# A change to a kernel

A Trainium2 kernel in raw Bass. Each change is traced through the code before it is run; then its result is given, and at the end why.

## The inputs

From the reference program:

~~~python
D_MODEL = 1024
BATCH = 1
SEQ = 512
DEPTH = 1
GRID_W = 64
CTX_LEN = 256
N_MIXERS = 4
EPS = 1e-6
N_MOD = 6
FNET_GROUPS = 4
FNET_GROUP_DIM = D_MODEL // FNET_GROUPS
NA_HEADS = 16
NA_HEAD_DIM = D_MODEL // NA_HEADS
NA_WIN_ROWS = 8
NA_WIN_COLS = 16
SG_CHUNK = 128
SG_GROUPS = 4
SG_DIM = D_MODEL
SG_GROUP_DIM = SG_DIM // SG_GROUPS
ATT_HEADS = 16
ATT_KV_HEADS = 4
ATT_GROUP = ATT_HEADS // ATT_KV_HEADS
ATT_HEAD_DIM = D_MODEL // ATT_HEADS
ATT_Q_BLOCK = 128
ROPE_THETA = 10000.0
FFN_DIM = 2816
FFN_CONV = 3
MIX_WIDTH = D_MODEL
RWKV_WIDTH = MIX_WIDTH // 2
POOL_WIDTH = MIX_WIDTH - RWKV_WIDTH
HEAD_SIZE = 64
N_HEADS = RWKV_WIDTH // HEAD_SIZE
D_DECAY_LORA = max(32, int(round(1.8 * RWKV_WIDTH ** 0.5 / 32)) * 32)
D_AAA_LORA = max(32, int(round(1.8 * RWKV_WIDTH ** 0.5 / 32)) * 32)
D_GATE_LORA = max(32, int(round(0.6 * RWKV_WIDTH ** 0.8 / 32)) * 32)
POOL_WINDOWS = (2, 4, 8, 16)
N_POOL_GROUPS = len(POOL_WINDOWS)
RWKV_COLS = sum(SPLIT_SIZES[:6])
def setup_inputs(seed=0):
    out = dict(first_inputs(seed))
    for name, value in second_inputs(seed + 1).items():
        if name != "x":
            out[name + "_2"] = value
    return out
def setup_inputs(seed=0):
    import zlib
    import numpy as np
    out = dict(_drawn_inputs(seed))
    spreads = {}
    factors = {'b_mod': 4.217,
     'g_norm_mix': 8.0,
     'g_norm_ffn': 7.515,
     'b_ffn_conv': 38.191,
     'w_lora_up_2': 7.835,
     'a0_2': 4.908,
     'ln_b_2': 8.0,
     'k_k_2': 3.08}
    for name, (base, spread) in spreads.items():
        noise = np.random.default_rng([zlib.crc32(name.encode()), seed]).standard_normal(out[name].shape)
        drawn = base * np.exp(spread * noise) if base else spread * noise
        out[name] = jnp.asarray(drawn.astype(out[name].dtype))
    for name, factor in factors.items():
        out[name] = (out[name] * factor).astype(out[name].dtype)
    return out
~~~

## The kernel

This version passes the check below. Parts that the changes do not touch are left out, as marked.

~~~python
from contextlib import ExitStack
import numpy as np
import concourse.bass as bass
from concourse import mybir
P = 128
T = 512
D = 1024
KT = D // P
F = 2816
FT = F // P
TT_ = T // P
FG = 256
NCOS = T // 2 + 2
NSIN = T // 2
NF = NCOS + NSIN
RW = 512
HS = 64
PAIRS = RW // P
CH = 64
NCH = T // CH
NCP = NCH // 2
EPS = 1e-6
GN_EPS = 64e-5
L2_EPS = 1e-12
KAPPA = float(np.exp(-0.5))
WINDOWS = (2, 4, 8, 16)
PADW = 16
LEVELS = (1, 2, 4, 8, 16, 32)
IN_STARTS_RW = [1536, 1600] + [s + P * p for p in range(PAIRS) for s in (512, 0, 1024)]
IN_STARTS = IN_STARTS_RW + [1696 + P * g for g in range(len(WINDOWS))]
U_DFT = 0
U_FNET = 1
# ... lines 33 to 36 left out
U_IN = U_DN1 + FT
U_OUT = U_IN + len(IN_STARTS)
U_UP2 = U_OUT + KT
U_DN2 = U_UP2 + 2 * FT
NU = U_DN2 + FT
RING = 4
AHEAD = 3
VEC = {}
NVEC = 0
# ... lines 46 to 51 left out
NCONST = 3 * P + len(WINDOWS) * PADW
NMASK = 4 * P + len(LEVELS) * P + P
INVERT = range(2, len(LEVELS) + 1)
LAST = len(LEVELS)
def fnet_bank(m):
    return 6 if m == 0 else (m - 1) % 4
class Buffers:
    def __init__(self, bank, MB, MK, planes, TT, T, U, X, AA, BT, KT, VT, MT, GH, S, RP, y, ysq, OV, sd):
        self.bank, self.MB, self.MK, self.planes, self.TT, self.T = bank, MB, MK, planes, TT, T
        self.U, self.X, self.AA, self.BT, self.KT, self.VT = U, X, AA, BT, KT, VT
        self.MT, self.GH, self.S, self.RP, self.y, self.ysq, self.OV, self.sd = MT, GH, S, RP, y, ysq, OV, sd
def _per_level(inner, outer):
    return [x.format(n=n) for n in INVERT for x in inner + (outer if n < LAST else [])]
PE_STEPS = (["tA", "tB", "tK", "tV"] + [f"L{i}" for i in range(NCP)] + [f"K{i}" for i in range(NCP)] + ["t1a", "t1b"]
# ... lines 66 to 68 left out
VE_STEPS = (["tB"] + [f"L{i}" for i in range(NCP)] + [f"K{i}" for i in range(NCP)] + ["D1a", "D1b", "t1b"]
            + _per_level(["D{n}a", "D{n}b"], ["t{n}b"])
            + ["GHb", "RP", "MTa", "MTb", "Na", "Nb"] + [f"S{c}" for c in range(1, NCH - 1)]
            + ["Y", "yc", "yn", "out"])
AC_STEPS = (["planes", "tA", "tK", "tV", "t1a"] + _per_level(["U{n}a", "U{n}b"], ["t{n}a"])
            + ["AV", "GHa", "OV", "sq", "sd", "affine"])
PO_STEPS = ["zero"] + [f"X{n}" for n in INVERT]
def at(steps, pair, name):
    return pair // 2 * len(steps) + steps.index(name) + 1
LAG = 14
def in_turns(pair_program, closing):
    def lane(q):
        for p in range(q, PAIRS, 2):
            yield from pair_program(p)
    even, odd, after_even = lane(0), lane(1), closing()
    for _ in range(LAG):
        next(even)
    for _ in even:
        next(odd)
    for _ in odd:
        next(after_even, None)
    for _ in after_even:
        pass
def build(nc, a_vec, a_const, a_mask, a_x, a_xt, a_cs, a_wmod, a_w, a_lora, a_pool, out):
    f32, f32r = mybir.dt.float32, mybir.dt.float32r
    ACT = mybir.ActivationFunctionType
    ALU = mybir.AluOpType
    MUL, ADD, SUB, MAX = ALU.mult, ALU.add, ALU.subtract, ALU.max
    with ExitStack() as ctx:
        lo_edge = (nc.sbuf_base + 63) // 64 * 64
        place = [lo_edge]
        def reserve(n_floats):
            o = place[0]
            place[0] += (4 * n_floats + 31) // 32 * 32
            return o
        def view(name, shape, offset, dt=f32):
            return nc.alloc_sbuf_tensor_at(name, shape, dt, offset=offset)
        def fresh(name, shape, dt=f32):
            return view(name, shape, reserve(int(np.prod(shape[1:]))), dt)
        raw = fresh("raw", [P, RING, D])
        o_whi, o_wlo = reserve(RING * D), reserve(RING * D)
# ... lines 110 to 112 left out
        o_act = reserve(2 * KT * T)
        act_hi = view("act_hi", [P, KT, T], o_act, f32r)
        act_lo = view("act_lo", [P, KT, T], o_act + 4 * KT * T, f32r)
        o_hid = reserve(2 * FT * T)
        hid_hi = view("hid_hi", [P, FT * T], o_hid, f32r)
        hid_lo = view("hid_lo", [P, FT * T], o_hid + 4 * FT * T, f32r)
        o_misc = reserve(3 * D)
        o_acc = reserve(D)
        sumsq = fresh("sumsq", [P, T])
        o_rstd = reserve(T)
        rstd = view("rstd", [P, T], o_rstd)
# ... lines 124 to 128 left out
        ident, ones, bones = const[:, 0:P], const[:, P:2 * P], const[:, 2 * P:3 * P]
        inv_count = const[:, 3 * P:]
# ... lines 131 to 133 left out
        def v(name, i=0, n=1):
            return vec[:, VEC[name] + i:VEC[name] + i + n]
        def mod(which, m):
            return mods[:, which * KT + m:which * KT + m + 1]
# ... lines 138 to 155 left out
        o_tb = o_misc + 4 * 4 * T
        def tiles(name, first, n=1):
            return view(name, [P, n, T], o_hid + 4 * T * first)
        rA, rR, rB, rK = (tiles(n, 4 * i, 4) for i, n in enumerate(("rA", "rR", "rB", "rK")))
        rV, rBonus, rG = tiles("rV", 16, 4), tiles("rBonus", 20, 4), tiles("rG", 24, 4)
        pooled = tiles("pooled", 28, 4)
        pk, sg, ag, cs, iv, nr, sq = (tiles(n, 32 + i) for i, n in enumerate(("pk", "sg", "ag", "cs", "iv", "nr", "sqk")))
        wa, gx, scan_mask = tiles("wa", 39), tiles("gx", 40), tiles("scan_mask", 41)
        pads = view("pads", [P, 2, T + 4], o_misc + 4 * T)
        diff = view("diff", [P, T], o_misc)
        lora = view("lora", [P, 2, RW], o_acc)
        g_lora = view("g_lora", [P, RW], o_tb)
        w_pool = view("w_pool", [P, len(WINDOWS), P], o_tb + 4 * T)
        pool_a = view("pool_a", [P, PADW + T], o_misc)
        pool_b = view("pool_b", [P, PADW + T], o_hid + 4 * T * 42)
        pool_c = view("pool_c", [P, PADW + T], o_hid + 4 * T * 32)
        pchunk = fresh("pchunk", [P, PAIRS, NCH])
        assert place[0] <= nc.sbuf_usable_end, (place[0], nc.sbuf_usable_end)
        act_out = view("act_out", [P, KT, T], o_act)
        def half_set(n, **places):
            def w(name, shape):
                return view(f"{name}{n}", shape, places[name])
            return Buffers(
                MB=w("MB", [P, NCP, 4, P]), MK=w("MK", [P, NCP, 4, P]), planes=w("planes", [P, NCP, 4, P]), TT=w("TT", [P, NCP, 2, P]),
                T=w("T", [P, NCP, 2, P]), U=w("U", [P, NCP, 2, P]), X=w("X", [P, NCP, 2, P]), AA=w("AA", [P, NCP, 2, P]),
                BT=w("BT", [P, T]), KT=w("KT", [P, T]), VT=w("VT", [P, T]),
                MT=view(f"MT{n}", [P, NCH, P], places["planes"]), GH=view(f"GH{n}", [P, 2, 2 * NCP, HS], places["planes"] + 8 * T),
                S=view(f"S{n}", [P, NCH, P], places["U"]), RP=view(f"RP{n}", [P, T], places["X"]),
                y=view(f"y{n}", [P, T], places["T"]), ysq=view(f"ysq{n}", [P, T], places["T"] + 4 * T),
                OV=view(f"OV{n}", [P, T], places["AA"]), sd=view(f"sd{n}", [P, T], places["AA"] + 4 * T), bank=4 * n)
        t4 = 4 * T
        sets = [half_set(0, MB=o_act, MK=o_act + 4 * t4, planes=o_act + 8 * t4, TT=o_hid + 32 * t4, T=o_hid + 34 * t4, U=o_hid + 36 * t4,
                         X=o_hid + 38 * t4, AA=o_hid + 40 * t4, BT=o_act + 12 * t4, KT=o_act + 13 * t4, VT=o_act + 14 * t4),
                half_set(1, MB=o_whi, MK=o_whi + 4 * t4, planes=o_wlo, TT=o_wlo + 6 * t4, T=o_wlo + 4 * t4, U=o_hid + 42 * t4,
                         X=o_misc, AA=o_misc + 2 * t4, BT=o_misc + 4 * t4, KT=o_act + 15 * t4, VT=o_rstd)]
        mask4 = sumsq
        mask_lv = view("mask_lv", [P, len(LEVELS) + 1, P], o_acc)
        mask_bd = mask_lv[:, len(LEVELS), :]
        ps = ctx.enter_context(nc.psum_tensor("ps", [P, 8, T], f32))
        sems = {}
        def sem(name):
            if name not in sems:
                sems[name] = ctx.enter_context(nc.semaphore(name))
            return sems[name]
# ... lines 200 to 205 left out
        tensor_step, vector_step, scalar_step, pool_step = ([sem(f"{e}_step{i}") for i in range(2)] for e in ("tensor", "vector", "scalar", "pool"))
        v_chain, a_chain = sem("v_chain"), sem("a_chain")
        block = ctx.enter_context(nc.Block())
        def step_waits(eng, p):
            def on(sems_, steps):
                return lambda name: eng.wait_ge(sems_[p % 2], at(steps, p, name))
            return on(tensor_step, PE_STEPS), on(vector_step, VE_STEPS), on(scalar_step, AC_STEPS), on(pool_step, PO_STEPS)
        def ffn_sems(s):
            return {n: sem(f"f{s}_{n}") for n in ("gate_read", "act_in", "silu", "val_read", "hid", "hid_hi", "hid_lo", "c1", "c2",
                                                  "down_tile", "x_new", "nx_hi", "nx_sq", "nx_lo", "nx_sum", "stat", "sd", "rstd")}
        @block.sync
        def _(sp):
            sp.dma_start(vec[:, :], a_vec).then_inc(sem("loaded_vec"), 16)
            for t in range(TT_):
                sp.dma_start(x_tok[:, t, :], a_x[t * P:(t + 1) * P, :]).then_inc(sem(f"loaded_x{t}"), 16)
            sp.dma_start(cs_raw[:, :, :], a_cs).then_inc(sem("loaded_cs"), 16)
            sp.dma_start(const[:, :], a_const).then_inc(sem("loaded_const"), 16)
            def load_unit(u, slot, turn):
                sp.dma_start(raw[:, slot, :], a_w[u]).then_inc(raw_full[slot], 16)
            def load_wm(i):
                if i >= 3:
                    sp.wait_ge(sem("wm_used"), i - 2)
                sp.dma_start(wm_ring[:, i % 3, :], a_wmod[i]).then_inc(wm_full[i % 3], 16)
            u = 0
            for i in range(6 * KT):
                load_wm(i)
                if i == 3:
                    sp.dma_start(xT[:, :, :], a_xt).then_inc(sem("loaded_xt"), 16)
                if i in (10, 16, 17, 18) or (i > 19 and i % 3 == 0):
                    if u >= RING:
                        sp.wait_ge(lo_done, u - RING + 1)
                    load_unit(u, u % RING, 0)
                    u += 1
            def load_through(first, last):
                n = first
                while n % RING and n < last:
                    sp.wait_ge(lo_done, n - RING + 1)
                    load_unit(n, n % RING, 0)
                    n += 1
                turns = (last - n) // RING
                if turns > 1:
                    with sp.Fori(0, turns) as i:
                        for j in range(RING):
                            sp.wait_ge(lo_done, i * RING + (n + j - RING + 1))
                            sp.dma_start(raw[:, j, :], a_w[bass.ds(i * RING + (n + j), 1)].rearrange("a p n -> p (a n)")).then_inc(raw_full[j], 16)
                    n += turns * RING
                while n < last:
                    sp.wait_ge(lo_done, n - RING + 1)
                    load_unit(n, n % RING, 0)
                    n += 1
            load_through(u, U_UP0 + 8)
            sp.wait_ge(sem("mod_mm"), 6)
            sp.dma_start(lora[:, :, :], a_lora[:, 0:2, :]).then_inc(sem("loaded_lora"), 16)
            sp.dma_start(g_lora[:, :], a_lora[:, 2, :]).then_inc(sem("loaded_lora"), 16)
            sp.dma_start(w_pool[:, :, :], a_pool).then_inc(sem("loaded_lora"), 16)
            load_through(U_UP0 + 8, U_OUT + 2)
            sp.wait_ge(sem("za_read"), PAIRS)
            sp.wait_ge(sem("in_read"), len(IN_STARTS))
            sp.dma_start(mask4[:, :], a_mask[:, 0:4 * P]).then_inc(sem("loaded_masks"), 16)
            sp.dma_start(mask_lv[:, :, :], a_mask[:, 4 * P:].rearrange("p (l t) -> p l t", t=P)).then_inc(sem("loaded_masks"), 16)
            load_through(U_OUT + 2, NU)
            for m in range(KT):
                sp.wait_ge(sem("y_out"), m + 1)
                sp.dma_start(out[m * P:(m + 1) * P, :], act_out[:, m, :]).then_inc(sem("stored"), 16)
            sp.wait_ge(sem("stored"), 16 * KT)
        @block.gpsimd
        def _(pool):
            def low(u, slot):
                pool.wait_ge(hi_done, u + 1)
                nc.gpsimd.tensor_tensor(w_lo[:, slot, :], raw[:, slot, :], w_hi[:, slot, :].bitcast(f32), SUB).then_inc(lo_done, 1)
            def low_through(first, last):
                assert first % RING == 0
                with pool.Fori(0, (last - first) // RING) as i:
                    for j in range(RING):
                        low(i * RING + (first + j), j)
                for u in range(first + (last - first) // RING * RING, last):
                    low(u, u % RING)
            low_through(0, U_OUT)
            u_next = U_OUT
            n_step = [0, 0]
            def pair(p):
                pe_did, ve_did, ac_did, _ = step_waits(pool, p)
                b = sets[p % 2]
                def did(name, ins):
                    n_step[p % 2] += 1
                    assert at(PO_STEPS, p, name) == n_step[p % 2]
                    ins.then_inc(pool_step[p % 2], 1)
                if p >= 2:
                    pool.wait_ge(vector_step[p % 2], at(VE_STEPS, p - 2, "out"))
                else:
                    pool.wait_ge(sem("in_done"), 1)
                if n_step[1 - p % 2]:
                    pool.wait_ge(pool_step[1 - p % 2], n_step[1 - p % 2])
                for h in range(2):
                    other = slice((1 - h) * HS, (2 - h) * HS)
                    for k in (0, 2):
                        ins = nc.gpsimd.memset(b.planes[other, :, k + h, :], 0.0)
                        if (h, k) != (1, 2):
                            n_chain[0] += 1
                            ins.then_inc(sem("pool_chain"), 1)
                            pool.wait_ge(sem("pool_chain"), n_chain[0])
                did("zero", ins)
                yield
                yield
                def joining(n):
                    if n == 2:
                        ve_did(f"L{NCP - 1}")
                    else:
                        pe_did(f"U{n - 1}b")
                    for c in range(NCP):
                        ins = nc.gpsimd.tensor_tensor(b.X[:, c, :, :], b.MB[:, c, 0:2, :], mask_lv[:, n - 1:n, :].to_broadcast([P, 2, P]), MUL)
                        if c < NCP - 1:
                            n_chain[0] += 1
                            ins.then_inc(sem("pool_chain"), 1)
                    did(f"X{n}", ins)
                joining(INVERT[0])
                yield
                for n in INVERT:
                    yield
                    if n < LAST:
                        joining(n + 1)
                        yield
                    yield
                for _ in range(4 + NCH + 4):
                    yield
            def closing():
                nonlocal u_next
                for waits in ((tensor_step, PE_STEPS, "GHb"), (tensor_step, PE_STEPS, f"S{NCH - 2}"), (tensor_step, PE_STEPS, f"S{NCH - 2}"), (vector_step, VE_STEPS, "out")):
                    steps, names, name = waits
                    yield
                    pool.wait_ge(steps[1], at(names, PAIRS - 1, name))
                    low(u_next, u_next % RING)
                    u_next += 1
            n_chain = [0]
            pool.wait_ge(sem("loaded_masks"), 32)
            in_turns(pair, closing)
            while u_next % RING:
# ... lines 343 to 346 left out
        def _(act):
            def after(s, n):
                act.wait_ge(s, n)
            def high(u, slot, turn, first=False):
                act.wait_ge(raw_full[slot], 16 * (turn + 1))
                if not first:
                    act.wait_ge(unit_used, u - RING + 1)
                nc.scalar.activation(w_hi[:, slot, :], raw[:, slot, :], ACT.Copy).then_inc(hi_done, 1)
            def high_n(u):
                if u < NU:
                    high(u, u % RING, u // RING, u < RING)
            n_chain = [0]
            def chain(ins):
                n_chain[0] += 1
                ins.then_inc(a_chain, 1)
                act.wait_ge(a_chain, n_chain[0])
            after(sem("loaded_vec"), 16)
            nc.scalar.activation(c_silu, v("c", 0, KT), ACT.Silu).then_inc(sem("c_silu"), 1)
# ... lines 365 to 368 left out
            after(sem("loaded_cs"), 16)
            nc.scalar.activation(cs_hi, cs_raw[:, :, :].rearrange("p a b -> p (a b)"), ACT.Copy).then_inc(sem("cs_hi"), 1)
            after(sem("x_rstd"), 1)
            for t in range(TT_):
                nc.scalar.activation(xn_hi[:, t * D:(t + 1) * D], x_tok[:, t, :], ACT.Copy, scale=x_ss[:, t:t + 1]).then_inc(sem("xn_hi"), 1)
            after(sem("cs_lo"), 1)
            for m in range(KT):
                b = 2 * (m % 3)
                after(sem("seq_mm"), m + 1)
                nc.scalar.activation(y_raw[:, m, 0:NCOS], ps[:, b, 0:NCOS], ACT.Copy).then_inc(sem("y_raw"), 1)
                nc.scalar.activation(y_raw[:, m, NCOS:NF], ps[:, b + 1, 0:NSIN], ACT.Copy).then_inc(sem("y_raw"), 1)
            for u in range(AHEAD):
# ... lines 381 to 391 left out
            def squares(s_new, s_sq, m, dst, ready=None):
                after(s_new, m + 1)
                if ready is not None:
                    after(*ready)
                nc.scalar.activation(dst, xT[:, m, :], ACT.Square).then_inc(s_sq, 1)
# ... lines 397 to 399 left out
            def root(s_stat, s_sd):
                after(s_stat, 1)
                nc.scalar.activation(rstd[:, :], ps[:, 6, :], ACT.Sqrt, bias=v("eps"), scale=1.0 / D).then_inc(s_sd, 1)
# ... lines 403 to 432 left out
            def b_conv(j):
                return vec[:, bass.ds(VEC["b_conv"] + j, 1)]
            def tap(k, j):
                return vec[:, bass.ds(VEC["conv"] + k * FT + j, 1)]
            def next_input(s, m, g):
                after(s["x_new"], m + 1)
                nc.scalar.activation(act_hi[:, m, :], xT[:, m, :], ACT.Copy, scale=v(g, m)).then_inc(s["nx_hi"], 1)
                nc.scalar.activation(sumsq[:, :] if m == 0 else sq_buf[:, m, :], xT[:, m, :], ACT.Square).then_inc(s["nx_sq"], 1)
# ... lines 441 to 458 left out
            for i in range(len(IN_STARTS)):
# ... lines 460 to 462 left out
                    after(sem("in_read"), 1)
                    nc.scalar.activation(wa[0:32, 0, :], wa[0:32, 0, :], ACT.Tanh).then_inc(sem("wa_ready"), 1)
                if i == 1:
                    after(sem("in_read"), 2)
                    nc.scalar.activation(gx[:, 0, :], gx[:, 0, :], ACT.Sigmoid).then_inc(sem("g_in"), 1)
                if 2 <= i < 2 + 3 * PAIRS and (i - 2) % 3 == 2:
# ... lines 469 to 474 left out
                    after(sem("in_read"), 3 + 3 * p)
# ... lines 476 to 482 left out
                    after(sem("g_mm"), p + 1)
                    nc.scalar.activation(rG[:, p, :], ps[:, 7, :], ACT.Copy).then_inc(sem("g_read"), 1)
            n_step = [0, 0]
            def pair(p):
                pe_did, ve_did, ac_did, po_did = step_waits(act, p)
                b = sets[p % 2]
                def did(name, ins):
                    n_step[p % 2] += 1
                    assert at(AC_STEPS, p, name) == n_step[p % 2], name
                    ins.then_inc(scalar_step[p % 2], 1)
                def copy(name, dst, bank, *pattern, **sizes):
                    pe_did(name)
                    src = ps[:, b.bank + bank, :]
                    did(name, nc.scalar.activation(dst, src.rearrange(*pattern, **sizes) if pattern else src, ACT.Copy))
                def squares_out(name, dst, half, bank):
                    copy(name, dst[:, slice(0, 2) if half == "a" else slice(2, 4), :, :], bank, "q (c h t) -> q c h t", c=2, h=2)
                po_did("zero")
                for k, src in ((0, rA), (2, rR)):
                    for h in range(2):
                        r = slice(h * HS, (h + 1) * HS)
                        ins = nc.scalar.activation(b.planes[r, :, k + h, :], src[r, p, :].rearrange("q (c t) -> q c t", t=P), ACT.Copy)
                        if (k, h) != (2, 1):
                            chain(ins)
                did("planes", ins)
                copy("tA", b.AA[:, :, :, 0:HS], 0, "q (c h k) -> q c h k", c=NCP, h=2)
                copy("tK", b.KT[:, :], 2)
                copy("tV", b.VT[:, :], 3)
                yield
                yield
                squares_out("t1a", b.T, "a", 0)
                yield
                for n in INVERT:
                    squares_out(f"U{n}a", b.U, "a", 2)
                    squares_out(f"U{n}b", b.U, "b", 3)
                    yield
                    yield
                    if n < LAST:
                        squares_out(f"t{n}a", b.T, "a", 2)
                        yield
                copy("AV", b.AA[:, :, :, HS:P], 2, "q (c h k) -> q c h k", c=NCP, h=2)
                yield
                copy("GHa", b.GH[:, :, 0:4, :], 0, "q (s g k) -> q g s k", s=4, g=2)
                yield
                copy("OV", b.OV[:, :], 2)
                yield
                yield
                for _ in range(1, NCH - 1):
                    yield
                yield
                ve_did("yc")
                did("sq", nc.scalar.activation(b.ysq[:, :], b.y[:, :], ACT.Square))
                yield
                pe_did("var")
                did("sd", nc.scalar.activation(b.sd[:, :], ps[:, b.bank + 1, :], ACT.Sqrt, bias=v("gn_eps"), scale=1.0 / HS))
                yield
                ve_did("yn")
                did("affine", nc.scalar.activation(b.y[:, :], b.y[:, :], ACT.Identity, bias=v("ln_b", p), scale=v("ln_w", p)))
                yield
            def mix_hi(p):
                nc.scalar.activation(act_hi[:, p, :], rG[:, p, :], ACT.Copy).then_inc(sem("mix_hi"), 1)
            def closing():
                act.wait_ge(vector_step[0], at(VE_STEPS, PAIRS - 2, "out"))
                mix_hi(0)
                yield
                act.wait_ge(vector_step[1], at(VE_STEPS, PAIRS - 3, "out"))
                mix_hi(1)
                yield
                mix_hi(2)
                yield
                for g in range(len(WINDOWS)):
                    after(sem("pool_mm"), g + 1)
                    nc.scalar.activation(act_hi[:, PAIRS + g, :], ps[:, g, :], ACT.Copy, scale=v("pool_scale", g)).then_inc(sem("pool_hi"), 1)
                    yield
                act.wait_ge(tensor_step[1], at(PE_STEPS, PAIRS - 1, "OV"))
                for u in range(U_OUT, U_OUT + AHEAD):
                    high_n(u)
                    yield
# ... lines 560 to 574 left out
        def _(ve):
            after = ve.wait_ge
            count = {}
            def chain(ins, name=None):
                s = v_chain if name is None else sem(name)
                count[name] = count.get(name, 0) + 1
                ins.then_inc(s, 1)
                ve.wait_ge(s, count[name])
            def tt(o, a, b, op, name=None):
                chain(nc.vector.tensor_tensor(o, a, b, op), name)
            def stt(o, a, s, b, op0, op1, name=None):
                chain(nc.vector.scalar_tensor_tensor(o, a, s, b, op0, op1), name)
            def tsc(o, a, s1, s2, op0, op1, name=None):
                chain(nc.vector.tensor_scalar(o, a, s1, s2, op0, op1), name)
# ... lines 589 to 596 left out
            def wm(i):
                vv, k = divmod(i, KT)
                after(wm_full[i % 3], 16 * (i // 3 + 1))
                if k == 0:
                    if vv:
                        after(sem("mod_mm"), vv)
                    tsc(mod_acc[:, :], wm_ring[:, i % 3, :], c_silu[:, 0:1], None, MUL, ALU.bypass, "wm_used")
                else:
                    stt(mod_acc[:, :], wm_ring[:, i % 3, :], c_silu[:, k:k + 1], mod_acc[:, :], MUL, ADD, "wm_used")
            def mod_out(vv):
                after(sem("mod_mm"), vv + 1)
                tt(mods[:, vv * KT:(vv + 1) * KT], ps[:, 7, vv * KT:(vv + 1) * KT], v("b_mod", vv * KT, KT), ADD, "mod_read")
# ... lines 609 to 622 left out
            def f_low(t):
                after(sem("f_hi"), t + 1)
                tt(act_lo[:, t, :], f_buf[:, t % 2, :], act_hi[:, t, :].bitcast(f32), SUB, "f_lo")
# ... lines 626 to 652 left out
            def inverse(s_sd, name):
                after(s_sd, 1)
                ve.wait_ge(s_sd, 1)
                chain(nc.vector.reciprocal(rstd[:, :], rstd[:, :]), name)
            inverse(sem("x0_sd"), "x0_rstd")
            def a_low(m):
                after(sem("a_hi"), m + 1)
                tt(act_lo[:, m, :], a_buf[:, m % 2, :], act_hi[:, m, :].bitcast(f32), SUB, "a_lo")
# ... lines 661 to 671 left out
                def tap(k, j):
                    return vec[:, bass.ds(VEC["conv"] + k * FT + j, 1)]
# ... lines 674 to 701 left out
                    ve.wait_ge(ffn_sems(0)["sd"], 1)
# ... lines 703 to 711 left out
                def low(m):
                    after(s["nx_hi"], m + 1)
                    stt(act_lo[:, m, :], xT[:, m, :], gains[:, m:m + 1], act_hi[:, m, :].bitcast(f32), MUL, SUB, f + "nx_lo")
# ... lines 715 to 747 left out
            tsc(one_minus_ka, v("k_a", 0, PAIRS), -1.0, 1.0, MUL, ADD)
            def shifted(i, dst):
                after(unit_used, U_IN + i + 1)
                pad = pads[:, i % 2, :]
                tt(pad[:, 1:T + 1], ps[:, i % 4, :], rstd[:, :], MUL)
                tt(diff[:, :], pad[:, 0:T], pad[:, 1:T + 1], SUB)
                stt(dst, diff[:, :], v("mu", i), pad[:, 1:T + 1], MUL, ADD, "in_read")
# ... lines 755 to 777 left out
                tt(rR[:, p, :], rR[:, p, :], cs[:, 0, :], MUL)
                after(sem("bonus_mm"), p + 1)
                tt(rBonus[:, p, :], ps[:, 6, :], rV[:, p, :], MUL, "prep")
            for b_ in (pool_a, pool_b, pool_c):
                chain(nc.vector.memset(b_[:, 0:PADW], 0.0))
            for g, win in enumerate(WINDOWS):
                i = 2 + 3 * PAIRS + g
                after(unit_used, U_IN + i + 1)
                tt(pool_a[:, PADW:], ps[:, i % 4, :], rstd[:, :], MUL, "in_read")
                src, k = pool_a, 1
                while k < win:
                    dst = pool_b if src is not pool_b else pool_c
                    chain(nc.vector.tensor_tensor(dst[:, PADW:], src[:, PADW:], src[:, PADW - k:PADW + T - k], ADD))
                    src, k = dst, 2 * k
                tt(pooled[:, g, 0:PADW], src[:, PADW:2 * PADW], inv_count[:, g * PADW:(g + 1) * PADW], MUL)
                tsc(pooled[:, g, PADW:], src[:, 2 * PADW:], 1.0 / win, None, MUL, ALU.bypass)
                tt(pooled[:, g, :], pooled[:, g, :], pool_a[:, PADW:], SUB, "pooled")
            after(unit_used, U_OUT)
            ve.sem_inc(sem("in_done"), 1)
            after(sem("loaded_masks"), 32)
            n_step = [0, 0]
            def pair(p):
                pe_did, ve_did, ac_did, po_did = step_waits(ve, p)
                b = sets[p % 2]
                def did(name, ins):
                    n_step[p % 2] += 1
                    assert at(VE_STEPS, p, name) == n_step[p % 2], name
                    ins.then_inc(vector_step[p % 2], 1)
                def bank(k, n=1):
                    return ps[:, b.bank + k, :]
                def bank4(k):
                    return bank(k).rearrange("q (c h t) -> q c h t", c=2, h=2)
                halves = (("a", slice(0, 2)), ("b", slice(2, 4)))
                pe_did("tB")
                did("tB", nc.vector.tensor_copy(b.BT[:, :], bank(1)))
                yield
                for k, M in (("L", b.MB), ("K", b.MK)):
                    for c in range(NCP):
                        pe_did(f"{k}{c}")
                        did(f"{k}{c}", nc.vector.tensor_tensor(M[:, c, :, :].rearrange("q h t -> q (h t)"), bank(c), mask4[:, :], MUL))
                ve_did(f"L{NCP - 1}")
                for half, c in halves:
                    chain(nc.vector.tensor_tensor(b.TT[:, c, :, :], b.MB[:, c, 0:2, :], mask_lv[:, 0:1, :].unsqueeze(1).to_broadcast([P, 2, 2, P]), MUL))
# ... lines 821 to 841 left out
                did("RP", nc.vector.tensor_tensor(b.RP[:, :], bank(3), rR[:, p, :], ADD))
# ... lines 843 to 848 left out
                for half, k, odd in (("a", 3, 0), ("b", 2, 1)):
                    pe_did(f"N{half}")
                    for c in range(odd, NCH, 2):
                        ins = nc.vector.scalar_tensor_tensor(b.S[:, c, :], bank(k)[:, (c // 2) * P:(c // 2 + 1) * P], pchunk[:, p, c:c + 1], mask_bd, MUL, MUL)
                        if c < NCH - 2 + odd:
                            ins.then_inc(sem("n_chain"), 1)
                    did(f"N{half}", ins)
                yield
# ... lines 857 to 878 left out
            def mix_lo(p):
                after(sem("mix_hi"), p + 1)
                tt(act_lo[:, p, :], rG[:, p, :], act_hi[:, p, :].bitcast(f32), SUB, "mix_lo")
            def pool_lo(g):
                after(sem("pool_hi"), g + 1)
                stt(act_lo[:, PAIRS + g, :], ps[:, g, :], v("pool_scale", g), act_hi[:, PAIRS + g, :].bitcast(f32), MUL, SUB, "pool_lo")
            def closing():
                for p in range(PAIRS - 1):
                    yield
                    mix_lo(p)
                for g in range(len(WINDOWS) - 1):
                    yield
                    pool_lo(g)
# ... lines 892 to 909 left out
        def _(pe):
            after = pe.wait_ge
            def three(o, wh, wl, xh, xl, start, stop):
                nc.tensor.matmul(o, wh, xh, start=start, stop=False)
                nc.tensor.matmul(o, wh, xl, start=False, stop=False)
                return nc.tensor.matmul(o, wl, xh, start=False, stop=stop)
            def blk(slot, b):
                return w_hi[:, slot, b * P:(b + 1) * P], w_lo[:, slot, b * P:(b + 1) * P]
            def mod_columns(vv):
                after(sem("wm_used"), KT * (vv + 1))
                for m in range(KT):
                    last = nc.tensor.matmul(ps[:, 7, vv * KT + m:vv * KT + m + 1], mod_acc[:, m * P:(m + 1) * P], ones[:, 0:1], start=True, stop=True)
                last.then_inc(sem("mod_mm"), 1)
# ... lines 923 to 951 left out
            def unit_by_output(u, slot, bank, ready=None):
                after(lo_done, u + 1)
                for k in range(KT):
                    if ready is not None:
                        after(ready, k + 1)
                    last = three(ps[:, bank, :], *blk(slot, k), act_hi[:, k, :], act_lo[:, k, :], k == 0, k == KT - 1)
                last.then_inc(unit_used, 1)
# ... lines 959 to 967 left out
            def stat(s_sum, n, s_stat, bank=6, sums=sumsq[:, :]):
                after(s_sum, n)
                nc.tensor.matmul(ps[:, bank, :], ones, sums, start=True, stop=True).then_inc(s_stat, 1)
# ... lines 971 to 989 left out
                def down(kt, u, slot, x, start, stop, signal=True):
                    after(lo_done, u + 1)
                    after(s["hid_lo"], kt + 1)
                    for m in range(KT):
                        last = three(ps[:, m, :], *blk(slot, m), hid_hi[:, x], hid_lo[:, x], start, stop)
                    last.then_inc(unit_used, 1)
# ... lines 996 to 1017 left out
            def mid_stats():
                after(s0["x_new"], KT)
                stat(s0["nx_sum"], KT - 1, s0["stat"])
                stat(sem("mid_sum"), KT - 1, sem("mid_stat"), 7, sq_mid[:, 0, :])
            ffn(1, U_UP1, U_DN1, s0["nx_lo"], mid_stats)
            def small_products(i):
# ... lines 1024 to 1036 left out
                if 2 <= i < 2 + 3 * PAIRS and (i - 2) % 3 == 2:
                    p = (i - 2) // 3
                    after(sem("sq_ready"), p + 1)
                    if p:
                        after(sem("prep"), p)
                    nc.tensor.matmul(ps[:, 6, :], bones, sq[:, 0, :], start=True, stop=True).then_inc(sem("ss_mm"), 1)
                if 5 <= i < 5 + 3 * PAIRS and (i - 5) % 3 == 1:
                    p = (i - 5) // 3
                    after(sem("rk_ready"), p + 1)
                    nc.tensor.matmul(ps[:, 6, :], bones, pk[:, 0, :], start=True, stop=True).then_inc(sem("bonus_mm"), 1)
            for i in range(len(IN_STARTS)):
                if i == 0:
                    after(s1["x_new"], KT)
                if i >= 4:
                    after(sem("in_read"), i - 3)
# ... lines 1052 to 1055 left out
            after(sem("in_done"), 1)
            n_step = [0, 0]
            def pair(p):
                _, ve_did, ac_did, po_did = step_waits(pe, p)
                b = sets[p % 2]
                def did(name, ins):
                    n_step[p % 2] += 1
                    assert at(PE_STEPS, p, name) == n_step[p % 2], name
                    ins.then_inc(tensor_step[p % 2], 1)
                def bank(k):
                    return ps[:, b.bank + k, :]
                if p >= 2:
                    pe.wait_ge(vector_step[p % 2], at(VE_STEPS, p - 2, "out"))
                for k, (name, src) in enumerate((("tA", rA), ("tB", rB), ("tK", rK), ("tV", rV))):
                    for c in range(NCP):
                        cols = slice(c * P, (c + 1) * P)
                        last = nc.tensor.transpose(bank(k)[:, cols], src[:, p, cols], ident)
                    did(name, last)
                yield
                ac_did("planes")
                ac_did("tV")
                ve_did("tB")
                for k, src in (("L", rB), ("K", rK)):
                    for c in range(NCP):
                        if k == "K":
                            ve_did(f"L{c}")
                        did(f"{k}{c}", nc.tensor.matmul(bank(c), src[:, p, c * P:(c + 1) * P], b.planes[:, c, :, :].rearrange("q h t -> q (h t)"), start=True, stop=True))
                yield
                def systems(half):
                    c0 = 0 if half == "a" else 2
                    return [(c, h, slice(((c - c0) * 2 + h) * P, ((c - c0) * 2 + h + 1) * P)) for c in (c0, c0 + 1) for h in range(2)]
                def flip(n, k0):
                    for k, half in enumerate("ab"):
                        ve_did(f"D{n}{half}")
                        for c, h, o in systems(half):
                            last = nc.tensor.transpose(bank(k0 + k)[:, o], b.TT[:, c, h, :], ident)
                        did(f"t{n}{half}", last)
# ... lines 1093 to 1170 left out
                yield
                yield
            def closing():
                pe.wait_ge(vector_step[0], at(VE_STEPS, PAIRS - 2, "out"))
                for g in range(len(WINDOWS)):
                    nc.tensor.matmul(ps[:, g, :], w_pool[:, g, :], pooled[:, g, :], start=True, stop=True).then_inc(sem("pool_mm"), 1)
                    yield
            in_turns(pair, closing)
# ... lines 1179 to 1195 left out
def _columns(a):
    return np.asarray(a).reshape(-1, P).T
def _by_output(w):
    return w.reshape(KT, P, -1, P).transpose(2, 1, 0, 3).reshape(-1, P, D)
# ... lines 1200 to 1210 left out
    inv = np.stack([1.0 / np.minimum(np.arange(PADW) + 1, w) for w in WINDOWS]).reshape(1, -1).repeat(P, 0)
# ... lines 1212 to 1218 left out
def kernel(**inputs):
# ... lines 1220 to 1233 left out
    def gated(a, b):
        return np.stack([_by_output(a), _by_output(b)], 1).reshape(-1, P, D)
# ... lines 1236 to 1254 left out
    args = [nc.dram_tensor(k, a.shape, mybir.dt.from_np(a.dtype), kind="ExternalInput").ap() for k, a in arrays.items()]
    result = nc.dram_tensor("result", (D, T), mybir.dt.float32, kind="ExternalOutput").ap()
# ... lines 1257 to 1260 left out
~~~

## The check

Each version is built for the chip and then run in the instruction-level simulator with its race detector on. The run must end, and the outputs must be finite and agree with the reference within bounds. A version can fail by a data race, a semaphore race, a deadlock, NaN or inf, wrong values, a read of memory that it has not written, or a refusal by the build. The simulator fills memory that was never written with NaN and refuses most reads of bytes that still belong to an earlier tile.

## Change 1, to the kernel above

~~~diff
--- before.py
+++ after.py
@@ -56,8 +56,8 @@
 def fnet_bank(m):
     return 6 if m == 0 else (m - 1) % 4
 class Buffers:
-    def __init__(self, bank, MB, MK, planes, TT, T, U, X, AA, BT, KT, VT, MT, GH, S, RP, y, ysq, OV, sd):
-        self.bank, self.MB, self.MK, self.planes, self.TT, self.T = bank, MB, MK, planes, TT, T
+    def __init__(self, bank, MB, MK, TT, T, U, X, AA, BT, KT, VT, MT, GH, S, RP, y, ysq, OV, sd):
+        self.bank, self.MB, self.MK, self.TT, self.T = bank, MB, MK, TT, T
         self.U, self.X, self.AA, self.BT, self.KT, self.VT = U, X, AA, BT, KT, VT
         self.MT, self.GH, self.S, self.RP, self.y, self.ysq, self.OV, self.sd = MT, GH, S, RP, y, ysq, OV, sd
 def _per_level(inner, outer):
@@ -70,9 +70,9 @@
             + _per_level(["D{n}a", "D{n}b"], ["t{n}b"])
             + ["GHb", "RP", "MTa", "MTb", "Na", "Nb"] + [f"S{c}" for c in range(1, NCH - 1)]
             + ["Y", "yc", "yn", "out"])
-AC_STEPS = (["planes", "tA", "tK", "tV", "t1a"] + _per_level(["U{n}a", "U{n}b"], ["t{n}a"])
+AC_STEPS = (["tA", "tK", "tV", "t1a"] + _per_level(["U{n}a", "U{n}b"], ["t{n}a"])
             + ["AV", "GHa", "OV", "sq", "sd", "affine"])
-PO_STEPS = ["zero"] + [f"X{n}" for n in INVERT]
+PO_STEPS = [f"X{n}" for n in INVERT]
 def at(steps, pair, name):
     return pair // 2 * len(steps) + steps.index(name) + 1
 LAG = 14
@@ -157,6 +157,7 @@
         def tiles(name, first, n=1):
             return view(name, [P, n, T], o_hid + 4 * T * first)
         rA, rR, rB, rK = (tiles(n, 4 * i, 4) for i, n in enumerate(("rA", "rR", "rB", "rK")))
+        rAR = view("rAR", [P, 2, 4, T], o_hid)
         rV, rBonus, rG = tiles("rV", 16, 4), tiles("rBonus", 20, 4), tiles("rG", 24, 4)
         pooled = tiles("pooled", 28, 4)
         pk, sg, ag, cs, iv, nr, sq = (tiles(n, 32 + i) for i, n in enumerate(("pk", "sg", "ag", "cs", "iv", "nr", "sqk")))
@@ -166,9 +167,8 @@
         lora = view("lora", [P, 2, RW], o_acc)
         g_lora = view("g_lora", [P, RW], o_tb)
         w_pool = view("w_pool", [P, len(WINDOWS), P], o_tb + 4 * T)
-        pool_a = view("pool_a", [P, PADW + T], o_misc)
         pool_b = view("pool_b", [P, PADW + T], o_hid + 4 * T * 42)
-        pool_c = view("pool_c", [P, PADW + T], o_hid + 4 * T * 32)
+        pool_c = view("pool_c", [P, PADW + T], o_misc)
         pchunk = fresh("pchunk", [P, PAIRS, NCH])
         assert place[0] <= nc.sbuf_usable_end, (place[0], nc.sbuf_usable_end)
         act_out = view("act_out", [P, KT, T], o_act)
@@ -176,19 +176,20 @@
             def w(name, shape):
                 return view(f"{name}{n}", shape, places[name])
             return Buffers(
-                MB=w("MB", [P, NCP, 4, P]), MK=w("MK", [P, NCP, 4, P]), planes=w("planes", [P, NCP, 4, P]), TT=w("TT", [P, NCP, 2, P]),
+                MB=w("MB", [P, NCP, 4, P]), MK=w("MK", [P, NCP, 4, P]), TT=w("TT", [P, NCP, 2, P]),
                 T=w("T", [P, NCP, 2, P]), U=w("U", [P, NCP, 2, P]), X=w("X", [P, NCP, 2, P]), AA=w("AA", [P, NCP, 2, P]),
                 BT=w("BT", [P, T]), KT=w("KT", [P, T]), VT=w("VT", [P, T]),
-                MT=view(f"MT{n}", [P, NCH, P], places["planes"]), GH=view(f"GH{n}", [P, 2, 2 * NCP, HS], places["planes"] + 8 * T),
+                MT=w("MT", [P, NCH, P]), GH=w("GH", [P, 2, 2 * NCP, HS]),
                 S=view(f"S{n}", [P, NCH, P], places["U"]), RP=view(f"RP{n}", [P, T], places["X"]),
                 y=view(f"y{n}", [P, T], places["T"]), ysq=view(f"ysq{n}", [P, T], places["T"] + 4 * T),
                 OV=view(f"OV{n}", [P, T], places["AA"]), sd=view(f"sd{n}", [P, T], places["AA"] + 4 * T), bank=4 * n)
         t4 = 4 * T
-        sets = [half_set(0, MB=o_act, MK=o_act + 4 * t4, planes=o_act + 8 * t4, TT=o_hid + 32 * t4, T=o_hid + 34 * t4, U=o_hid + 36 * t4,
+        sets = [half_set(0, MB=o_act, MK=o_act + 4 * t4, MT=o_act + 8 * t4, GH=o_act + 10 * t4, TT=o_hid + 32 * t4, T=o_hid + 34 * t4, U=o_hid + 36 * t4,
                          X=o_hid + 38 * t4, AA=o_hid + 40 * t4, BT=o_act + 12 * t4, KT=o_act + 13 * t4, VT=o_act + 14 * t4),
-                half_set(1, MB=o_whi, MK=o_whi + 4 * t4, planes=o_wlo, TT=o_wlo + 6 * t4, T=o_wlo + 4 * t4, U=o_hid + 42 * t4,
+                half_set(1, MB=o_whi, MK=o_whi + 4 * t4, MT=o_wlo, GH=o_wlo + 2 * t4, TT=o_wlo + 6 * t4, T=o_wlo + 4 * t4, U=o_hid + 42 * t4,
                          X=o_misc, AA=o_misc + 2 * t4, BT=o_misc + 4 * t4, KT=o_act + 15 * t4, VT=o_rstd)]
         mask4 = sumsq
+        mask2 = sumsq.rearrange("p (k t) -> p k t", t=P)[:, 1:3, :]
         mask_lv = view("mask_lv", [P, len(LEVELS) + 1, P], o_acc)
         mask_bd = mask_lv[:, len(LEVELS), :]
         ps = ctx.enter_context(nc.psum_tensor("ps", [P, 8, T], f32))
@@ -260,7 +261,7 @@
             sp.dma_start(w_pool[:, :, :], a_pool).then_inc(sem("loaded_lora"), 16)
             load_through(U_UP0 + 8, U_OUT + 2)
             sp.wait_ge(sem("za_read"), PAIRS)
-            sp.wait_ge(sem("in_read"), len(IN_STARTS))
+            sp.wait_ge(ffn_sems(1)["stat"], 1)
             sp.dma_start(mask4[:, :], a_mask[:, 0:4 * P]).then_inc(sem("loaded_masks"), 16)
             sp.dma_start(mask_lv[:, :, :], a_mask[:, 4 * P:].rearrange("p (l t) -> p l t", t=P)).then_inc(sem("loaded_masks"), 16)
             load_through(U_OUT + 2, NU)
@@ -282,6 +283,33 @@
                     low(u, u % RING)
             low_through(0, U_OUT)
             u_next = U_OUT
+            def pooling(g, win):
+                def step(ins):
+                    n_chain[0] += 1
+                    ins.then_inc(sem("pool_chain"), 1)
+                    pool.wait_ge(sem("pool_chain"), n_chain[0])
+                x = pooled[:, g, :]
+                pool.wait_ge(sem("in_read"), 2 + 3 * PAIRS + g + 1)
+                step(nc.gpsimd.tensor_tensor(pool_b[:, PADW:PADW + 1], x[:, 0:1], ones[:, 0:1], MUL))
+                step(nc.gpsimd.tensor_tensor(pool_b[:, PADW + 1:], x[:, 1:T], x[:, 0:T - 1], ADD))
+                src, k = pool_b, 2
+                while k < win:
+                    dst = pool_b if src is not pool_b else pool_c
+                    step(nc.gpsimd.tensor_tensor(dst[:, PADW:], src[:, PADW:], src[:, PADW - k:PADW + T - k], ADD))
+                    src, k = dst, 2 * k
+                inv = inv_count[:, g * PADW:(g + 1) * PADW]
+                step(nc.gpsimd.tensor_tensor(src[:, PADW:2 * PADW], src[:, PADW:2 * PADW], inv, MUL))
+                step(nc.gpsimd.tensor_tensor(src[:, 2 * PADW:], src[:, 2 * PADW:], inv[:, PADW - 1:PADW].to_broadcast([P, T - PADW]), MUL))
+                nc.gpsimd.tensor_tensor(x, src[:, PADW:], x, SUB).then_inc(sem("pooled"), 1)
+                pool.wait_ge(sem("pooled"), g + 1)
+            n_chain = [0]
+            pool.wait_ge(sem("in_read"), 2 + 3 * PAIRS)
+            for b_ in (pool_b, pool_c):
+                n_chain[0] += 1
+                nc.gpsimd.memset(b_[:, 0:PADW], 0.0).then_inc(sem("pool_chain"), 1)
+                pool.wait_ge(sem("pool_chain"), n_chain[0])
+            for g, win in enumerate(WINDOWS):
+                pooling(g, win)
             n_step = [0, 0]
             def pair(p):
                 pe_did, ve_did, ac_did, _ = step_waits(pool, p)
@@ -290,21 +318,6 @@
                     n_step[p % 2] += 1
                     assert at(PO_STEPS, p, name) == n_step[p % 2]
                     ins.then_inc(pool_step[p % 2], 1)
-                if p >= 2:
-                    pool.wait_ge(vector_step[p % 2], at(VE_STEPS, p - 2, "out"))
-                else:
-                    pool.wait_ge(sem("in_done"), 1)
-                if n_step[1 - p % 2]:
-                    pool.wait_ge(pool_step[1 - p % 2], n_step[1 - p % 2])
-                for h in range(2):
-                    other = slice((1 - h) * HS, (2 - h) * HS)
-                    for k in (0, 2):
-                        ins = nc.gpsimd.memset(b.planes[other, :, k + h, :], 0.0)
-                        if (h, k) != (1, 2):
-                            n_chain[0] += 1
-                            ins.then_inc(sem("pool_chain"), 1)
-                            pool.wait_ge(sem("pool_chain"), n_chain[0])
-                did("zero", ins)
                 yield
                 yield
                 def joining(n):
@@ -336,7 +349,6 @@
                     pool.wait_ge(steps[1], at(names, PAIRS - 1, name))
                     low(u_next, u_next % RING)
                     u_next += 1
-            n_chain = [0]
             pool.wait_ge(sem("loaded_masks"), 32)
             in_turns(pair, closing)
             while u_next % RING:
@@ -496,14 +508,6 @@
                     did(name, nc.scalar.activation(dst, src.rearrange(*pattern, **sizes) if pattern else src, ACT.Copy))
                 def squares_out(name, dst, half, bank):
                     copy(name, dst[:, slice(0, 2) if half == "a" else slice(2, 4), :, :], bank, "q (c h t) -> q c h t", c=2, h=2)
-                po_did("zero")
-                for k, src in ((0, rA), (2, rR)):
-                    for h in range(2):
-                        r = slice(h * HS, (h + 1) * HS)
-                        ins = nc.scalar.activation(b.planes[r, :, k + h, :], src[r, p, :].rearrange("q (c t) -> q c t", t=P), ACT.Copy)
-                        if (k, h) != (2, 1):
-                            chain(ins)
-                did("planes", ins)
                 copy("tA", b.AA[:, :, :, 0:HS], 0, "q (c h k) -> q c h k", c=NCP, h=2)
                 copy("tK", b.KT[:, :], 2)
                 copy("tV", b.VT[:, :], 3)
@@ -778,20 +782,10 @@
                 tt(rR[:, p, :], rR[:, p, :], cs[:, 0, :], MUL)
                 after(sem("bonus_mm"), p + 1)
                 tt(rBonus[:, p, :], ps[:, 6, :], rV[:, p, :], MUL, "prep")
-            for b_ in (pool_a, pool_b, pool_c):
-                chain(nc.vector.memset(b_[:, 0:PADW], 0.0))
-            for g, win in enumerate(WINDOWS):
+            for g in range(len(WINDOWS)):
                 i = 2 + 3 * PAIRS + g
                 after(unit_used, U_IN + i + 1)
-                tt(pool_a[:, PADW:], ps[:, i % 4, :], rstd[:, :], MUL, "in_read")
-                src, k = pool_a, 1
-                while k < win:
-                    dst = pool_b if src is not pool_b else pool_c
-                    chain(nc.vector.tensor_tensor(dst[:, PADW:], src[:, PADW:], src[:, PADW - k:PADW + T - k], ADD))
-                    src, k = dst, 2 * k
-                tt(pooled[:, g, 0:PADW], src[:, PADW:2 * PADW], inv_count[:, g * PADW:(g + 1) * PADW], MUL)
-                tsc(pooled[:, g, PADW:], src[:, 2 * PADW:], 1.0 / win, None, MUL, ALU.bypass)
-                tt(pooled[:, g, :], pooled[:, g, :], pool_a[:, PADW:], SUB, "pooled")
+                tt(pooled[:, g, :], ps[:, i % 4, :], rstd[:, :], MUL, "in_read")
             after(unit_used, U_OUT)
             ve.sem_inc(sem("in_done"), 1)
             after(sem("loaded_masks"), 32)
@@ -812,9 +806,10 @@
                 did("tB", nc.vector.tensor_copy(b.BT[:, :], bank(1)))
                 yield
                 for k, M in (("L", b.MB), ("K", b.MK)):
-                    for c in range(NCP):
-                        pe_did(f"{k}{c}")
-                        did(f"{k}{c}", nc.vector.tensor_tensor(M[:, c, :, :].rearrange("q h t -> q (h t)"), bank(c), mask4[:, :], MUL))
+                    for i in range(NCP):
+                        c0, h = i // 2 * 2, i % 2
+                        pe_did(f"{k}{i}")
+                        did(f"{k}{i}", nc.vector.tensor_tensor(M[:, c0:c0 + 2, h:4:2, :], bank4(i), mask2.unsqueeze(1).to_broadcast([P, 2, 2, P]), MUL))
                 ve_did(f"L{NCP - 1}")
                 for half, c in halves:
                     chain(nc.vector.tensor_tensor(b.TT[:, c, :, :], b.MB[:, c, 0:2, :], mask_lv[:, 0:1, :].unsqueeze(1).to_broadcast([P, 2, 2, P]), MUL))
@@ -1072,14 +1067,20 @@
                         last = nc.tensor.transpose(bank(k)[:, cols], src[:, p, cols], ident)
                     did(name, last)
                 yield
-                ac_did("planes")
-                ac_did("tV")
-                ve_did("tB")
                 for k, src in (("L", rB), ("K", rK)):
-                    for c in range(NCP):
+                    for i in range(NCP):
+                        c0, h = i // 2 * 2, i % 2
+                        r = slice(h * HS, (h + 1) * HS)
                         if k == "K":
-                            ve_did(f"L{c}")
-                        did(f"{k}{c}", nc.tensor.matmul(bank(c), src[:, p, c * P:(c + 1) * P], b.planes[:, c, :, :].rearrange("q h t -> q (h t)"), start=True, stop=True))
+                            ve_did(f"L{i}")
+                        elif i == 1:
+                            ve_did("tB")
+                        else:
+                            ac_did({0: "tA", 2: "tK", 3: "tV"}[i])
+                        for c in (c0, c0 + 1):
+                            cols = slice(c * P, (c + 1) * P)
+                            last = nc.tensor.matmul(bank(i)[:, (c - c0) * 2 * P:(c - c0 + 1) * 2 * P], src[r, p, cols], rAR[r, :, p, cols], start=True, stop=True)
+                        did(f"{k}{i}", last)
                 yield
                 def systems(half):
                     c0 = 0 if half == "a" else 2
@@ -1171,6 +1172,7 @@
                 yield
                 yield
             def closing():
+                after(sem("pooled"), len(WINDOWS))
                 pe.wait_ge(vector_step[0], at(VE_STEPS, PAIRS - 2, "out"))
                 for g in range(len(WINDOWS)):
                     nc.tensor.matmul(ps[:, g, :], w_pool[:, g, :], pooled[:, g, :], start=True, stop=True).then_inc(sem("pool_mm"), 1)
~~~

### Trace

1. Hunks in order.
- `Buffers` loses `planes`. `AC_STEPS` loses "planes" and `PO_STEPS` loses "zero".
- `rAR` [P,2,4,T] is laid over `o_hid`.
- `pool_a` is gone; `pool_c` moves to `o_misc`.
- MT and GH get their own places.
- `mask2` is a view of `sumsq`.
- SP waits on f1 `stat` in place of `in_read` 18 before the mask loads.
- Pool gains `pooling`, loses the memsets and the waits on VE "out", `in_done` and the other set's `pool_step`.
- ACT loses the planes copies.
- VE loses the pool sums, and its L/K product is regrouped.
- PE's L/K become half-height matmuls. PE closing waits `pooled` 4.

2. Aliases. `rA` is tiles 0-3 and `rR` tiles 4-7, 2048 bytes each. `rAR[r, 0, p]` is tile p and `rAR[r, 1, p]` is tile 4+p, so the view names exactly rA and rR. Old planes took 4 t4; MT was at +0 and GH at `8*T` bytes = 2 t4. The new places are o_act+8 t4 and +10 t4, and o_wlo and +2 t4: the same bytes. Neither buffer moves.

3. L/K on PE. For i=0: c0=0, h=0, r=0:64. c=0 writes bank 0 columns 0-255, c=1 columns 256-511. For i=1: h=1, r=64:128, bank 1. For i=3: c0=2, h=1, bank 3. Contraction is 64 rows where the old planes had zeros in the other half, so the sums agree. Operands are [64,128] and [64,2,128], with outputs of 256 fp32 in one bank; start partition 64 is one of the row positions the Trainium skill lists for TensorE. Can two row tiles meet in one bank at the same time, which the skill's PSUM page forbids? Each bank gets one h in this step, and both its matmuls use the same row tile. K0 into bank 0 waits `ve_did("L0")`, hence after L0's matmuls were read. The Trainium skill's PSUM page says `first_mm` clears bits and not data, so c=1's `start=True` leaves columns 0-255 standing.

4. PE waits for the banks. tA is read by ACT from bank 0, tB by VE from bank 1, tK and tV by ACT from banks 2 and 3. The new order waits "tA", "tB", "tK", "tV" at i = 0, 1, 2, 3, each for its own bank. The dropped "planes" wait guarded only the planes. The rA and rR data come under `in_done`, waited by PE before `pair`.

5. VE product. `bank4(i)` is (chunk, A or R, t). The output `M[:, c0:c0+2, h:4:2, :]` picks slots h and h+2, i.e. A of head h and R of head h, which matches `planes[k + h]`. Mask slots 1 and 2 are one A slot and one R slot; the old layout had A,A,R,R, provided the two heads share a mask (the table is left out in `_tables`). The output has free steps 512, 256, 1: three dims, within the 3-D patterns. One input is in PSUM and one in SBUF. Each write waits `pe_did`, on the second matmul, and matmuls complete in program order.

6. Does anyone take "L{c}" as chunk c being ready? VE's TT waits L3; Pool's `joining(2)` waits L3, which on VE follows L0-L2. A PE user of MK lies in left-out lines of `pair`; PE waits D1 for `t1`, and D1 follows every K in `VE_STEPS`, so a later PE read is covered.

7. Removed Pool waits. For p>=2, X must not be written while RP of p-2 (same bytes) is in use. `joining(2)` waits L3 of pair p in the same set's vector semaphore, a count beyond "out" of p-2. The `in_done` wait for p<2 is implied by L3 as well. `pool_chain` is now never waited upon after `pooling`, so its increments in `joining` can satisfy no wait. Yield counts are unchanged, so the interleaving stands.

8. Removed ACT wait `po_did("zero")`. ACT now begins with `copy("tA")`, writing AA, which aliases OV and sd. PE's tA for p>=2 comes after `vector_step` "out" of p-2. For p<2 it comes after `in_done`. That orders the write.

9. `pooling` by hand. Win 2: pool_b[16] = x0*1, pool_b[17:528] = x[1:512]+x[0:511], both 511 wide; no loop. Win 4: k=2, dst pool_c[16:] = pool_b[16:]+pool_b[14:526], pad zeroed. Win 8: pool_c at k=2, then pool_b at k=4. Win 16: k=8 into pool_c. Element 0 gets no neighbour, as before. The first 16 columns take `inv`, the other 496 take `inv[15]` = 1/win. Finally x = src - x, the old pooled value. Every step waits its own completion on Pool, and all operands are SBUF, as Pool requires. `ones` holds 1.0, since `stat` sums with it and divides by D.

10. When may Pool touch these bytes? pool_c is 528 floats, 2112 bytes at `o_misc`: it covers `diff` and 64 bytes of `pads`. Is `shifted` still using them? Pool first waits `in_read` 14; each `in_read` increment sits on the stt that last reads `diff` and `pad`, for i = 0..13. VE prep after that, in left-out lines, is not shown using either. pool_b is tile 42, past `scan_mask` at 41; the hid reads by PE precede the IN units behind `in_read`. `pooled` g is written by VE with increment 15+g, exactly the count Pool waits for. `const` was loaded before the PE use of `ones` which `mod_mm` reports to VE, so Pool is ordered transitively.

11. Later owners. pool_c lies in X1, which Pool itself writes after its last waited step; RP1 comes later from VE. pool_b lies in U1, written by ACT after PE's U2a; whether PE waits X2 there is in a left-out part of `pair`, but X is that level's operand written by Pool, and Pool issues X only after pooling. AA1 starts at o_misc+2 t4, clear of 2112 bytes.

12. PE closing waits `pooled` 4; Pool increments it once per group before any `pair`. Pool's prior `low_through(0, U_OUT)` does not depend on pooling, and neither does `in_read`. No cycle.

13. SP wait. mask4 overwrites `sumsq`: is f1 `stat` the last read? `stat` increments on the matmul that reads sums, after `nx_sum`. Squares in the IN phase go to `sq`, not `sumsq`. mask_lv covers `lora`, whose users are reported by `za_read` 4, still waited. That f1 `stat` is incremented lies in left-out lines; the semaphore is in the named set and `rstd` for the IN units needs it.

14. The riskiest new access is Pool's early use of `o_misc` beside VE's pair preparation, closed by `pool.wait_ge(sem("in_read"), 2 + 3 * PAIRS)`; next is the early mask load, closed by `stat` and `za_read`. No fault was found; the forecast is a pass, with some doubt left for the unseen preparation lines.

Verdict before the run: it passes the check (chance of passing: 86 in 100).

### Result

The version read memory that it had not written, or went out of bounds.

~~~text
RuntimeError: Attempt to read data for sbuf tensor rAR_81 (id: 38) accessed memory that's potentially conflicting with
  - rA_77 (line 105, 
~~~

## Trying a fix

The message, cut after "line 105,", refuses a read through `rAR_81` of bytes that belong to `rA_77`. `rA` and `rR` are separate allocations at tiles 0-3 and 4-7; change 1 adds `rAR = view("rAR", [P, 2, 4, T], o_hid)` over the same eight tiles. The preparation writes through the old names, as in `tt(rR[:, p, :], ...)`, and nothing writes `rAR`. The first L matmul then takes `rAR[r, :, p, cols]` as its moving operand. Equal addresses do not pass ownership from one tensor to another; only a write does. A repair has to make writer and reader share one tensor. Slicing `rA` and `rR` out of `rAR` does that without a copy and keeps the half-height matmul. `mask4` and `mask2` already share `sumsq`; MT, GH and `pool_c` are written under their own names.

~~~diff
--- before.py
+++ after.py
@@ -157,6 +157,7 @@
         def tiles(name, first, n=1):
             return view(name, [P, n, T], o_hid + 4 * T * first)
-        rA, rR, rB, rK = (tiles(n, 4 * i, 4) for i, n in enumerate(("rA", "rR", "rB", "rK")))
         rAR = view("rAR", [P, 2, 4, T], o_hid)
+        rA, rR = rAR[:, 0, :, :], rAR[:, 1, :, :]
+        rB, rK = (tiles(n, 8 + 4 * i, 4) for i, n in enumerate(("rB", "rK")))
         rV, rBonus, rG = tiles("rV", 16, 4), tiles("rBonus", 20, 4), tiles("rG", 24, 4)
         pooled = tiles("pooled", 28, 4)
~~~

Every write through `rA` or `rR` now writes `rAR`, so the matmul reads its own tensor. The offsets stay: `rA` at tile 0, `rR` at 4, `rB` at 8, `rK` at 12, and no space is added. The slices are access patterns and not tensors; the printed uses only index them, as `a_lora[:, 2, :]` already does. A left-out use that needs a tensor, or a fault hidden behind the first L product, such as the mask layout, remains possible. A pass is likely. Chance of passing: 85 in 100.

The patched version passed the check.

The run confirms that the refusal came from the second allocation, and that no other fault in this check lay behind it. The instructions and addresses stay as they were: the patch only quiets the check, adds no order and gives up nothing of the change. It was not run on a chip. "Nothing writes `rAR`" holds for the printed lines only, and that MT and the second half of GH are written under their own names rests on left-out lines.

## Why change 1 failed

The rule that decides is the stated check: the simulator refuses most reads of bytes that still belong to an earlier tile. It goes by the tensor that wrote them, even where the addresses agree.

Before the change, the L and K products took their moving operand from `b.planes`. Pool's memsets and the Scalar engine's copies had written it under that name, so reader and writer shared one tensor.

On a chip the matmul would read the intended bytes, ordered by the `in_done` wait.

The trace in hindsight. Step 2 went wrong: "`rAR[r, 0, p]` is tile p and `rAR[r, 1, p]` is tile 4+p, so the view names exactly rA and rR." The arithmetic is right, but equal addresses were taken for equal ownership. The printed clue was `return nc.alloc_sbuf_tensor_at(name, shape, dt, offset=offset)`, which makes each `view` a tensor of its own. Step 3 then passed `rAR[r, :, p, cols]` on shape and start partition alone.

Other reuse in this kernel, such as `RP` over `X` or `S` over `U`, writes through the new name first.

Step 14 ranked the early `o_misc` use as riskiest; the fault was met at the new operand instead, and the patched version passed with that early use in place.

To carry over. When a change adds a second allocation over live bytes so that one operand can span two buffers, check that something writes through the new name before it is read; under this simulator the same address does not suffice, whereas slices of one allocation do.
